# A change to a kernel

A Trainium2 kernel in Tile for eight cores. Each change is traced through the code before it is run; then its result is given, and at the end why.

## The inputs

From the reference program:

~~~python
D_MODEL = 1024
BATCH = 1
SEQ = 1024
DEPTH = 1
ATT_HEAD_DIM = 64
ATT_HEADS = (D_MODEL // 2) // ATT_HEAD_DIM
ATT_W = ATT_HEADS * ATT_HEAD_DIM
IDX_HEADS = 4
IDX_DIM = 64
TOPK_MAX = 256
Q_BLOCK = 128
HG_KDIM = 128
HG_VDIM = 128
HG_HEADS = (D_MODEL // 2) // HG_VDIM
HG_W = HG_HEADS * HG_VDIM
HG_CHUNK = 64
MIX_W = ATT_W + HG_W
D_FF = 4 * D_MODEL
ROPE_THETA = 10000.0
ALPHA = (2.0 * DEPTH) ** 0.25
BETA = (8.0 * DEPTH) ** -0.25
LN_EPS = 1e-5
RMS_EPS = 1e-6
SPLIT_SIZES = (ATT_W, ATT_W, ATT_W,
               IDX_HEADS * IDX_DIM, IDX_DIM, IDX_HEADS,
               HG_HEADS * HG_KDIM, HG_HEADS * HG_KDIM,
               HG_W, HG_W)
N_IN_COLS = sum(SPLIT_SIZES)
kernel_name = "hymba_dsa_hgrn2_deepnorm"
_drawn_inputs = setup_float32
def setup_float32(seed: int = 0) -> dict:
    key = jax.random.key(0)
    ks = jax.random.split(key, 12)
    f32 = jnp.float32
    x = jax.random.normal(ks[0], (BATCH, SEQ, D_MODEL), f32)
    w_in = jax.random.normal(ks[1], (DEPTH, D_MODEL, N_IN_COLS), f32) * D_MODEL ** -0.5
    w_o = jax.random.normal(ks[2], (DEPTH, MIX_W, D_MODEL), f32) * (MIX_W ** -0.5 * BETA)
    lb_logits = jax.random.normal(ks[3], (DEPTH + 1, HG_HEADS, HG_KDIM), f32) * 0.5
    hg_norm_g = 1.0 + 0.02 * jax.random.normal(ks[4], (DEPTH, HG_HEADS, HG_VDIM), f32)
    ln1_g = 1.0 + 0.02 * jax.random.normal(ks[5], (DEPTH, D_MODEL), f32)
    ln1_b = 0.02 * jax.random.normal(ks[6], (DEPTH, D_MODEL), f32)
    w_up = jax.random.normal(ks[7], (DEPTH, D_MODEL, D_FF), f32) * D_MODEL ** -0.5
    w_down = jax.random.normal(ks[8], (DEPTH, D_FF, D_MODEL), f32) * (D_FF ** -0.5 * BETA)
    ln2_g = 1.0 + 0.02 * jax.random.normal(ks[9], (DEPTH, D_MODEL), f32)
    ln2_b = 0.02 * jax.random.normal(ks[10], (DEPTH, D_MODEL), f32)
    return {"x": x, "w_in": w_in, "w_o": w_o, "lb_logits": lb_logits, "hg_norm_g": hg_norm_g,
            "ln1_g": ln1_g, "ln1_b": ln1_b, "w_up": w_up, "w_down": w_down,
            "ln2_g": ln2_g, "ln2_b": ln2_b}
def setup_float32(seed=0):
    import zlib
    import numpy as np
    out = dict(_drawn_inputs(seed))
    spreads = {}
    factors = {}
    for name, (base, spread) in spreads.items():
        noise = np.random.default_rng([zlib.crc32(name.encode()), seed]).standard_normal(out[name].shape)
        drawn = base * np.exp(spread * noise) if base else spread * noise
        out[name] = __import__('jax').numpy.asarray(drawn.astype(out[name].dtype))
    for name, factor in factors.items():
        out[name] = (out[name] * factor).astype(out[name].dtype)
    return out
def setup_inputs():
    return {k: jnp.asarray(v).astype(jnp.bfloat16) for k, v in setup_float32(0).items()}
~~~

## The kernel

This version passes the check below. Parts that the changes do not touch are left out, as marked.

~~~python
import numpy as np
from ml_dtypes import bfloat16 as BFN
import concourse.bass as bass
from concourse import mybir
from concourse.alu_op_type import AluOpType as alu
from concourse.dve_ops import TENSOR_ADD_SAT
AF = mybir.ActivationFunctionType
BF = mybir.dt.bfloat16
F32 = mybir.dt.float32
AX = mybir.AxisListType
ET = mybir.EngineType
ALL = [list(range(8))]
K1, K2 = 7, 7
SB = float(2.0 ** 100)
W2 = 1.25
ALPHA = float(2.0 ** 0.25)
def input_shard_spec():
    return {"x": (None, ("core_a", "core_b", "hbm"), None)}
def _consts():
    pos = np.arange(1024, dtype=np.float32)
    inv = np.power(np.float32(10000.0), -np.arange(32, dtype=np.float32) / np.float32(32))
    ang = pos[:, None] * inv[None, :]
    cos, sin = np.cos(ang), np.sin(ang)
# ... lines 24 to 26 left out
    offs = []
    for n, w in ((K1, 1.0), (K2, W2)):
        for _ in range(n):
            w = w / 2.0
            offs += [-255.5, 0.5 * w, -0.5 * w]
    offs = np.tile(np.array(offs, np.float32), (1024, 1))
    tab = np.concatenate([cos, sin, m, offs], axis=1).astype(np.float32)
    idx = np.arange(1024, dtype=np.float32)
    cm = np.where(idx[None, :] <= pos[:, None], np.float32(0.0), np.float32(-1e18)).astype(BFN)
    tri = (np.arange(128)[:, None] <= np.arange(128)[None, :]).astype(np.float32)
# ... lines 37 to 42 left out
def kernel(tc, ins, outs):
    nc = tc.nc
    V, A, P, T, S = nc.vector, nc.scalar, nc.gpsimd, nc.tensor, nc.sync
    tab_np, cm_np, id_np, misc_np = _consts()
    tab_d = nc.inline_tensor(tab_np, "tabc")
    cm_d = nc.inline_tensor(cm_np, "cmaskc")
# ... lines 49 to 54 left out
    with tc.sbuf_pool(name="wts", bufs=1) as wp, tc.sbuf_pool(name="act", bufs=1) as sp, \
            tc.sbuf_pool(name="rot", bufs=2) as rp, tc.sbuf_pool(name="prb", bufs=3) as ap, \
            tc.tile_pool(name="psb", bufs=2, space=bass.MemoryType.PSUM) as pb, \
            tc.tile_pool(name="psm", bufs=2, space=bass.MemoryType.PSUM) as pm, \
            tc.tile_pool(name="pst", bufs=2, space=bass.MemoryType.PSUM) as pt, \
            tc.manual_schedule(engines={ET.PE, ET.Activation, ET.DVE, ET.Pool, ET.SP}):
        def sync_dep(a, b, why):
            tc.add_manual_dep(a.ins, b.ins.name,
                              mybir.DependencyInfo(mybir.DependencyClass.Sync, mybir.DependencyReason.DATA), reason=why)
        def wload(name, tag, c0, n=512):
            wt = wp.tile([128, 8, n], BF, name=name, tag=tag)
            d = S.dma_start(out=wt[:], in_=w_in[:, :, c0:c0 + n])
            return wt, d
        x_sb = sp.tile([128, 1024], BF, name="x_sb")
        A.dma_start(out=x_sb[:], in_=ins["x"][0])
        idb = sp.tile([128, 128], BF, name="idb")
        A.dma_start(out=idb[:], in_=id_d[:, :])
        w_idx = wp.tile([128, 8, 324], BF, name="w_idx", tag="w_idx")
        A.dma_start(out=w_idx[:], in_=w_in[:, :, 1536:1860])
        pid = S.partition_id()
        A.preload_act_table_set("natural_log_exp_and_others")
        tab = sp.tile([128, 72 + 3 * (K1 + K2)], F32, name="tab")
        S.dma_start(out=tab[:], in_=tab_d[bass.ds(pid * 128, 128), :])
        sm8 = sp.tile([24, 128], BF, name="sm8")
        S.dma_start(out=sm8[0:8, :], in_=ins["lb_logits"].rearrange("l h k -> (l h) k"))
        S.dma_start(out=sm8[8:16, :], in_=ins["ln1_g"][0].rearrange("(k p) -> k p", p=128))
        S.dma_start(out=sm8[16:24, :], in_=ins["ln1_b"][0].rearrange("(k p) -> k p", p=128))
        w_f, _ = wload("w_f", "u3", 2372)
        w_k, _ = wload("w_k", "u0", 512)
        cos, sin, mcol = tab[:, 0:32], tab[:, 32:64], tab[:, 64:72]
        ones = sp.tile([128, 1], BF, name="ones")
        P.memset(ones[:], 1.0)
        t0 = sp.tile([128, 2], F32, name="t0")
        P.memset(t0[:, 0:1], 0.5)
        P.memset(t0[:, 1:2], 0.0)
        epsr = sp.tile([128, 2], F32, name="epsr")
        P.memset(epsr[:, 0:1], 1e-6)
        P.memset(epsr[:, 1:2], 1e-5)
        kx = sp.tile([128, 4, 640], BF, name="kx")
        P.memset(kx[:], 0.0)
        om = sp.tile([128, 8], F32, name="om")
        P.tensor_scalar(out=om[:], in0=mcol, scalar1=-1.0, scalar2=1.0, op0=alu.mult, op1=alu.add)
        def transposes(t, src, n, o=0):
            for i in range(n):
                T.transpose(t[:, o + i, :], src[:, i * 128:(i + 1) * 128], idb[:])
        def tps():
            return pt.tile([128, 8, 128], BF, name="tp")
        warm = sp.tile([128, 512], BF, name="warm", tag="z0")
        V.memset(warm[:], 0.0)
        def warmup(n):
            w_ps = pm.tile([128, 512], F32, name="mm")
            for i in range(n):
                T.matmul(w_ps[:], warm[:, 0:128], warm[:], start=(i == 0), stop=(i == n - 1))
        warmup(6)
        xt_ps = tps()
        transposes(xt_ps, x_sb, 8)
        xT = sp.tile([128, 8, 128], BF, name="xT", tag="xT")
        V.tensor_copy(xT[:], xt_ps[:])
        def rope(eng, dst, src, nh, tmp1, tmp2):
            s4 = src.rearrange("p (h t d) -> p h t d", t=2, d=32)
            a4 = tmp1.rearrange("p (h t d) -> p h t d", t=2, d=32)
            b4 = tmp2.rearrange("p (h t d) -> p h t d", t=2, d=32)
            d4 = dst.rearrange("p (h t d) -> p h t d", t=2, d=32)
            c4 = cos.unsqueeze(1).unsqueeze(1).to_broadcast([128, nh, 2, 32])
            s3 = sin.unsqueeze(1).to_broadcast([128, nh, 32])
            eng.tensor_tensor(out=a4, in0=s4, in1=c4, op=alu.mult)
            eng.tensor_tensor(out=b4[:, :, 0, :], in0=s4[:, :, 1, :], in1=s3, op=alu.mult)
            eng.tensor_tensor(out=b4[:, :, 1, :], in0=s4[:, :, 0, :], in1=s3, op=alu.mult)
            eng.tensor_tensor(out=d4[:, :, 0, :], in0=a4[:, :, 0, :], in1=b4[:, :, 0, :], op=alu.subtract)
            eng.tensor_tensor(out=d4[:, :, 1, :], in0=a4[:, :, 1, :], in1=b4[:, :, 1, :], op=alu.add)
        def proj_rows(w, n=512):
            ps = pm.tile([128, 512], F32, name="mm")
            for k in range(8):
                T.matmul(ps[:, 0:n], xT[:, k, :], w[:, k, :], start=(k == 0), stop=(k == 7))
            return ps
        def proj_cols(w):
            ps = pm.tile([128, 512], F32, name="mm")
            for h in range(4):
                for k in range(8):
                    T.matmul(ps[:, h * 128:(h + 1) * 128], w[:, k, h * 128:(h + 1) * 128], xT[:, k, :],
                             start=(k == 0), stop=(k == 7))
            return ps
        def allgather(dst, src, stream=None, before=None):
            with tc.collective(replica_groups=ALL, shared_outs=[dst], sems=1, stream=stream) as cc:
                (recv,) = cc.sems
                if before:
                    before()
                inc = cc.remote_dma_broadcast_einops(dst, src, remote_sem=recv, repeat="R p f -> S p R f")
                cc.wait_inc(recv, inc, acquire=[dst])
        ix_ps = proj_rows(w_idx, 324)
        ixr = sp.tile([128, 384], BF, name="ixr")
        r1 = sp.tile([128, 320], F32, name="r1", tag="h1")
        r2 = sp.tile([128, 320], F32, name="r2", tag="h2")
        rope(V, ixr[:, 256:320], ix_ps[:, 256:320], 1, r1[:, 256:320], r2[:, 256:320])
        V.tensor_copy(ixr[:, 320:384], ixr[:, 256:320])
        it_ps = tps()
        T.transpose(it_ps[:, 2, :], ixr[:, 256:384], idb[:])
        ik_mine = sp.tile([128, 128], BF, name="ik_mine")
        V.tensor_copy(ik_mine[:], it_ps[:, 2, :])
        ik_all = sp.tile([128, 8, 128], BF, name="ik_all", tag="key")
        allgather(ik_all[:], ik_mine[:])
        rope(V, ixr[:, 0:256], ix_ps[:, 0:256], 4, r1[:, 0:256], r2[:, 0:256])
        iw = sp.tile([128, 4], F32, name="iw")
        V.tensor_copy(iw[:], ix_ps[:, 320:324])
        iq_ps = tps()
        transposes(iq_ps, ixr, 2)
        iqT = sp.tile([128, 2, 128], BF, name="iqT")
        A.copy(iqT[:], iq_ps[:, 0:2, :])
        T.transpose(iq_ps[:, 4, 0:24], sm8[:], idb[0:24, 0:24])
        smT = sp.tile([128, 24], F32, name="smT")
        V.tensor_copy(smT[:], iq_ps[:, 4, 0:24])
        lb = sp.tile([128, 8], F32, name="lb")
        V.tensor_tensor(out=lb[:, 0:4], in0=smT[:, 4:8], in1=smT[:, 0:4], op=alu.subtract)
        A.activation(out=lb[:, 4:8], in_=lb[:, 0:4], func=AF.Exp)
        V.tensor_scalar(out=lb[:, 4:8], in0=lb[:, 4:8], scalar1=1.0, scalar2=None, op0=alu.add)
        V.reciprocal(out=lb[:, 0:4], in_=lb[:, 4:8])
        V.tensor_scalar(out=lb[:, 4:8], in0=lb[:, 0:4], scalar1=-1.0, scalar2=1.0, op0=alu.mult, op1=alu.add)
        f_ps = pm.tile([128, 512], F32, name="mm")
        def f_proj(h, ks):
            for k in ks:
                T.matmul(f_ps[:, h * 128:(h + 1) * 128], w_f[:, k, h * 128:(h + 1) * 128], xT[:, k, :],
                         start=(k == 0), stop=(k == 7))
        acc = sp.tile([128, 1024], F32, name="acc", tag="acc")
        for h in range(4):
            lg = pb.tile([128, 1024], F32, name="big")
            hs = (h % 2) * 64
            for c in range(2):
                mm0 = T.matmul(lg[:, c * 512:(c + 1) * 512], iqT[hs:hs + 64, h // 2, :],
                               ik_all[hs:hs + 64, c * 4:(c + 1) * 4, :], start=True, stop=True)
                if h == 0 and c == 0:
                    cm = sp.tile([128, 1024], BF, name="cm", tag="cm")
                    d = S.dma_start(out=cm[:], in_=cm_d[bass.ds(pid * 128, 128), :])
                    sync_dep(d, mm0, "indexer gather first")
            if h == 0:
                V.tensor_scalar(out=acc[:], in0=lg[:], scalar1=0.0, scalar2=iw[:, 0:1], op0=alu.max, op1=alu.mult)
            else:
                rl = rp.tile([128, 1024], F32, name="rl", tag="rl")
                A.activation(out=rl[:], in_=lg[:], func=AF.Relu)
                V.scalar_tensor_tensor(out=acc[:], in0=rl[:], scalar=iw[:, h:h + 1], in1=acc[:], op0=alu.mult, op1=alu.add)
            if h == 1:
                f_proj(0, range(0, 4))
            if h == 2:
                f_proj(0, range(4, 8))
        for h in range(1, 4):
            f_proj(h, range(8))
        misc = sp.tile([128, 896], BF, name="misc")
        S.dma_start(out=misc[:], in_=misc_d[:, :])
        tri, reset, ahi, alo = misc[:, 0:128], misc[:, 128:640], misc[:, 640:768], misc[:, 768:896]
        w_v, _ = wload("w_v", "u1", 1024)
        w_hq, _ = wload("w_hq", "s0", 1860)
        w_q, _ = wload("w_q", "u2", 0)
        w_i, _ = wload("w_i", "s1", 2884)
        w_g, _ = wload("w_g", "s2", 3396)
        ng = sp.tile([128, 512], BF, name="ng")
        S.dma_start(out=ng[:], in_=ins["hg_norm_g"][0].rearrange("h v -> (h v)").partition_broadcast(128))
        wo_sb = wp.tile([128, 8, 1024], BF, name="wo_sb")
        ea = sp.tile([128, 512], F32, name="ea", tag="h1")
        A.activation(out=ea[:], in_=f_ps[:], func=AF.Relu, bias=40.0)
        A.activation(out=ea[:], in_=ea[:], func=AF.Exp, scale=-1.0, bias=40.0)
        l1 = sp.tile([128, 512], F32, name="l1", tag="h2")
        A.activation(out=l1[:], in_=ea[:], func=AF.Ln, bias=1.0)
        l2 = sp.tile([128, 512], F32, name="l2", tag="h3")
# ... lines 217 to 219 left out
        P.tensor_tensor(out=l2[:], in0=l2[:], in1=l1[:], op=alu.subtract)
        kv_mine = sp.tile([128, 1024], BF, name="kv_mine", tag="kvm")
        hold = {}
        km = sp.tile([128, 512], F32, name="km")
        q1 = sp.tile([128, 512], F32, name="q1", tag="h4")
        q2 = sp.tile([128, 512], F32, name="q2", tag="h5")
        kv_all = sp.tile([128, 8, 1024], BF, name="kv_all", tag="kvall")
        def make_kv():
            k_ps = proj_rows(w_k)
            k_sb = sp.tile([128, 512], F32, name="k_sb", tag="ksb")
            A.copy(k_sb[:], k_ps[:])
            A.activation(out=km[:], in_=l1[:], func=AF.Exp, scale=-1.0)
            v_ps = proj_rows(w_v)
            A.copy(kv_mine[:, 512:1024], v_ps[:])
            k_r = sp.tile([128, 512], BF, name="k_r", tag="kqr")
            rope(P, k_r[:], k_sb[:], 8, q1[:], q2[:])
            P.tensor_scalar(out=km[:], in0=km[:], scalar1=-1.0, scalar2=1.0, op0=alu.mult, op1=alu.add)
            hq_ps = proj_cols(w_hq)
            hold["hq"] = hq = sp.tile([128, 512], F32, name="hq", tag="h1")
            for h in range(4):
                sl = slice(h * 128, (h + 1) * 128)
                A.activation(out=hq[:, sl], in_=hq_ps[:, sl], func=AF.Copy, scale=lb[:, 4 + h:5 + h])
            kt_ps = tps()
            transposes(kt_ps, k_r, 4)
            A.copy(kv_mine[:, 0:512].rearrange("p (a b) -> p a b", a=4), kt_ps[:, 0:4, :])
        allgather(kv_all[:], kv_mine[:], before=make_kv)
        hq = hold["hq"]
        seen = sp.tile([1, 16], BF, name="seen")
        S.dma_start(out=seen[:, 0:8], in_=kv_all[0:1, 0, 0:8])
# ... lines 249 to 251 left out
        q_sb = sp.tile([128, 512], F32, name="q_sb", tag="ksb")
        A.copy(q_sb[:], qp_ps[:])
        cc_ = sp.tile([128, 512], F32, name="cc_", tag="h3b")
        edx = wp.tile([128, 1024], F32, name="edx", tag="w_idx")
        cmx, ed = edx[:, 0:512], edx[:, 512:1024]
        dl = sp.tile([128, 260], F32, name="dl")
        dl_all = sp.tile([128, 8, 260], F32, name="dl_all")
        hv = sp.tile([128, 512], BF, name="hv")
        qd = sp.tile([128, 512], BF, name="qd")
        qb = sp.tile([128, 512], BF, name="qb")
        q_r = sp.tile([128, 512], BF, name="q_r", tag="kqr")
        qT = sp.tile([128, 4, 128], BF, name="qT")
        atm = sp.tile([128, 512], BF, name="atm")
        gn = sp.tile([128, 512], F32, name="gn", tag="h2")
        def stage_scan():
# ... lines 267 to 274 left out
            rr = sp.tile([128, 4, 5], F32, name="rr")
# ... lines 276 to 278 left out
            ee = sp.tile([128, 4, 4, 4], F32, name="ee")
# ... lines 280 to 283 left out
            e0 = sp.tile([128, 4, 4], F32, name="e0")
            A.activation(out=e0[:], in_=rr[:, :, 0:4], func=AF.Exp)
            def make_dl():
                P.tensor_tensor(out=qd[:], in0=hq[:], in1=ed[:], op=alu.mult)
                kf = sp.tile([128, 4, 4, 32], BF, name="kf")
# ... lines 289 to 295 left out
                kfT = sp.tile([128, 4, 128], BF, name="kfT")
                A.copy(kfT[:], kft_ps[:, 0:4, :])
                dl_ps = pm.tile([128, 512], F32, name="mm")
# ... lines 299 to 313 left out
            gsb = sp.tile([128, 512], F32, name="gsb", tag="h1")
            gs = sp.tile([128, 512], F32, name="gs", tag="h3")
# ... lines 316 to 320 left out
            at_ps = pm.tile([128, 512], F32, name="mm")
# ... lines 322 to 327 left out
            P.tensor_tensor(out=gn[:], in0=gs[:], in1=ng[:], op=alu.mult)
        def stage_mask():
            V.tensor_tensor(out=atm[:].rearrange("p (h t) -> p h t", h=4), in0=hold["at"][:].rearrange("p (h t) -> p h t", h=4),
                            in1=tri.unsqueeze(1).to_broadcast([128, 4, 128]), op=alu.mult)
        st = sp.tile([128, 8], F32, name="st")
        am = sp.tile([128, 1024], F32, name="am", tag="am")
        V.tensor_reduce(out=st[:, 0:1], in_=acc[:], axis=AX.X, op=alu.min)
        V.tensor_tensor_reduce(out=am[:], in0=acc[:], in1=cm[:], scale=1.0, scalar=-1e30, op0=alu.add, op1=alu.max, accum_out=st[:, 1:2])
        V.tensor_scalar(out=st[:, 2:3], in0=st[:, 1:2], scalar1=st[:, 0:1], scalar2=1e-18, op0=alu.subtract, op1=alu.max)
        V.tensor_scalar(out=st[:, 3:4], in0=st[:, 2:3], scalar1=1.0 + 2.0 ** -6, scalar2=None, op0=alu.mult)
        V.reciprocal(out=st[:, 4:5], in_=st[:, 3:4])
        key = sp.tile([128, 1024], BF, name="key", tag="key")
        V.tensor_scalar(out=key[:], in0=am[:], scalar1=st[:, 0:1], scalar2=st[:, 4:5], op0=alu.subtract, op1=alu.mult)
        V.tensor_scalar(out=st[:, 5:6], in0=st[:, 0:1], scalar1=st[:, 4:5], scalar2=-1.0, op0=alu.mult, op1=alu.mult)
        A.activation(out=am[:], in_=am[:], func=AF.Identity, scale=st[:, 4:5], bias=st[:, 5:6])
        junk = sp.tile([128, 1024], BF, name="junk", tag="junk")
        cnt = sp.tile([128, K1 + K2 + 1], F32, name="cnt")
        fills = {2: stage_scan, K1 + 4: stage_mask}
        def bisect(tcur, w, n, base):
            for i in range(n):
                w = w / 2.0
                xab = rp.tile([128, 3], F32, name="xab")
                o = 72 + 3 * (base + i)
                V.tensor_scalar(out=xab[:], in0=tab[:, o:o + 3], scalar1=tcur, scalar2=None, op0=alu.add)
                V.tensor_scalar(out=junk[:], in0=key[:], scalar1=tcur, scalar2=None, op0=alu.is_ge, op1=alu.add,
                                accum_out=cnt[:, base + i:base + i + 1])
                tn = rp.tile([128, 1], F32, name="tn")
                V.custom_op(TENSOR_ADD_SAT, out=tn[:], in0=cnt[:, base + i:base + i + 1], in1=xab[:, 0:1], s0=xab[:, 1:2], s1=xab[:, 2:3])
                tcur = tn[:]
                if base + i in fills:
                    fills[base + i]()
            return tcur
        t1 = bisect(t0[:, 0:1], 1.0, K1, 0)
        cen = sp.tile([128, 1], F32, name="cen")
        V.tensor_scalar(out=cen[:], in0=t1, scalar1=-(2.0 ** -10), scalar2=None, op0=alu.add)
        key = sp.tile([128, 1024], BF, name="key2", tag="key2")
        V.tensor_scalar(out=key[:], in0=am[:], scalar1=cen[:], scalar2=128.0, op0=alu.subtract, op1=alu.mult)
        t3 = bisect(t0[:, 1:2], W2, K2, K1)
        wl = W2 / 2.0 ** K2
        st2 = sp.tile([128, 3], F32, name="st2")
        V.tensor_scalar(out=st2[:, 0:1], in0=t3, scalar1=0.5 * wl, scalar2=None, op0=alu.add)
        V.tensor_scalar(out=st2[:, 1:2], in0=t3, scalar1=-0.5 * wl, scalar2=None, op0=alu.add)
        gt = sp.tile([128, 1024], BF, name="gt", tag="key")
        V.tensor_scalar(out=gt[:], in0=key[:], scalar1=st2[:, 0:1], scalar2=None, op0=alu.is_ge, op1=alu.add,
                        accum_out=cnt[:, K1 + K2:K1 + K2 + 1])
        V.tensor_scalar(out=junk[:], in0=key[:], scalar1=st2[:, 1:2], scalar2=None, op0=alu.is_ge)
        eq = sp.tile([128, 1024], BF, name="eq", tag="cm")
        V.tensor_tensor(out=eq[:], in0=junk[:], in1=gt[:], op=alu.subtract)
        V.tensor_scalar(out=st[:, 7:8], in0=cnt[:, K1 + K2:K1 + K2 + 1], scalar1=-1.0, scalar2=256.0, op0=alu.mult, op1=alu.add)
        gts = sp.tile([128, 1024], BF, name="gts", tag="acc")
        A.activation(out=gts[:], in_=gt[:], func=AF.Copy, scale=SB, bias=-SB)
        cum = sp.tile([128, 1024], F32, name="cum", tag="am")
        V.tensor_tensor_scan(out=cum[:], data0=ones[:].to_broadcast([128, 1024]), data1=eq[:], initial=0.0, op0=alu.mult, op1=alu.add)
        mb = sp.tile([128, 1024], BF, name="mb")
        V.scalar_tensor_tensor(out=mb[:], in0=cum[:], scalar=st[:, 7:8], in1=eq[:], op0=alu.is_le, op1=alu.mult)
        V.scalar_tensor_tensor(out=mb[:], in0=mb[:], scalar=SB, in1=gts[:], op0=alu.mult, op1=alu.add)
        g2 = sp.tile([128, 4, 1024], BF, name="g2")
        for i, nme in enumerate(("ln1_g", "ln1_b", "ln2_g", "ln2_b")):
            S.dma_start(out=g2[:, i, :], in_=ins[nme][0].partition_broadcast(128))
        wus, wds = [], []
        slots = [("s3", "u3"), ("u0", "u1"), ("u2", "s0"), ("s1", "s2")]
        def ffn_load(n):
            if n == 4:
                both = sp.tile([128, 8192], BF, name="wx", tag="kvall")
                wu = both[:, 0:4096].rearrange("p (k f) -> p k f", k=8)
                wd = both[:, 4096:8192].rearrange("p (k f) -> p k f", k=4)
            else:
                su, sd = slots[n if n < 4 else n - 5]
                wu = wp.tile([128, 8, 512], BF, name=f"wu{n}", tag=su)[:]
                wd = wp.tile([128, 4, 1024], BF, name=f"wd{n}", tag=sd)[:]
            S.dma_start(out=wu, in_=w_up[:, :, n * 512:(n + 1) * 512])
            S.dma_start(out=wd, in_=w_dn[:, n * 4:(n + 1) * 4])
            wus.append(wu)
            wds.append(wd)
        for n in range(4):
            ffn_load(n)
        mix = sp.tile([128, 1024], BF, name="mix", tag="kvm")
        mixT = sp.tile([128, 4, 128], BF, name="mixT", tag="xT")
        def stage_state():
            dpr = sp.tile([128, 8, 4], F32, name="dpr")
            P.tensor_tensor(out=dpr[:], in0=dl_all[:, :, 256:260], in1=mcol.unsqueeze(2).to_broadcast([128, 8, 4]), op=alu.mult)
            P.tensor_tensor(out=dpr[:], in0=dpr[:], in1=om[:].unsqueeze(2).to_broadcast([128, 8, 4]), op=alu.add)
            wsc = sp.tile([128, 8, 4], F32, name="wsc")
            P.memset(wsc[:, 6, :], 1.0)
            for c in range(5, -1, -1):
                P.tensor_tensor(out=wsc[:, c, :], in0=wsc[:, c + 1, :], in1=dpr[:, c + 1, :], op=alu.mult)
            P.tensor_tensor(out=wsc[:, 0:7, :], in0=wsc[:, 0:7, :], in1=mcol[:, 0:7].unsqueeze(2).to_broadcast([128, 7, 4]), op=alu.mult)
            s_ps = pm.tile([128, 512], F32, name="mm")
            for c in range(7):
                uc = rp.tile([128, 512], BF, name="uc", tag="hr")
                P.tensor_tensor(out=uc[:].rearrange("p (h v) -> p h v", h=4), in0=dl_all[:, c, 0:256].bitcast(BF).rearrange("p (h v) -> p h v", h=4),
                                in1=wsc[:, c, :].unsqueeze(2).to_broadcast([128, 4, 128]), op=alu.mult)
                T.matmul(s_ps[:], idb[:], uc[:], start=(c == 0), stop=(c == 6))
            s_in = sp.tile([128, 512], BF, name="s_in")
            A.copy(s_in[:], s_ps[:])
            ho_ps = pm.tile([128, 512], F32, name="mm")
            for h in range(4):
                sl = slice(h * 128, (h + 1) * 128)
                T.matmul(ho_ps[:, sl], atm[:, sl], hv[:, sl], start=True, stop=False)
                T.matmul(ho_ps[:, sl], qb[:, sl], s_in[:, sl], start=False, stop=True)
            ms = sp.tile([128, 4], F32, name="ms")
            jk = sp.tile([128, 512], BF, name="jk", tag="kqr")
            for h in range(4):
                sl = slice(h * 128, (h + 1) * 128)
                A.activation(out=jk[:, sl], in_=ho_ps[:, sl], func=AF.Square, accum_out=ms[:, h:h + 1])
            A.activation(out=ms[:], in_=ms[:], func=AF.Ln, scale=1.0 / 128, bias=epsr[:, 0:1])
            A.activation(out=ms[:], in_=ms[:], func=AF.Exp, scale=-0.5)
            hraw = sp.tile([128, 512], F32, name="hraw", tag="h5")
            for h in range(4):
                sl = slice(h * 128, (h + 1) * 128)
                A.activation(out=hraw[:, sl], in_=ho_ps[:, sl], func=AF.Copy, scale=ms[:, h:h + 1])
            P.tensor_tensor(out=mix[:, 512:1024], in0=hraw[:], in1=gn[:], op=alu.mult)
        stage_state()
        o_ps = pm.tile([128, 512], F32, name="mm")
        nmx = sp.tile([128, 8], F32, name="nmx")
        smx = sp.tile([128, 8], F32, name="smx")
        rs = sp.tile([128, 8], F32, name="rs")
        pks, pts = {}, {}
        y_ps = None
        def qk(h):
            hs = (h % 2) * 64
            s_ = pb.tile([128, 1024], F32, name="big")
            for c in range(2):
                T.matmul(s_[:, c * 512:(c + 1) * 512], qT[hs:hs + 64, h // 2, :],
                         kv_all[hs:hs + 64, c * 4:(c + 1) * 4, (h // 2) * 128:(h // 2 + 1) * 128], start=True, stop=True)
            sn = rp.tile([128, 1024], F32, name="sn", tag="rl")
            V.tensor_tensor_reduce(out=sn[:], in0=s_[:], in1=mb[:], scale=-0.125, scalar=3e38, op0=alu.add, op1=alu.min,
                                   accum_out=nmx[:, h:h + 1])
            p_ = ap.tile([128, 1024], BF, name="p_")
            A.activation(out=p_[:], in_=sn[:], func=AF.Exp, scale=-1.0, bias=nmx[:, h:h + 1], accum_out=smx[:, h:h + 1])
            pks[h] = p_
        def ptrans(h):
            tp = tps()
            transposes(tp, pks[h], 8)
            pT = rp.tile([128, 8, 128], BF, name="pT")
            if h % 2 == 0:
                V.tensor_copy(pT[:], tp[:])
            else:
                A.copy(pT[:], tp[:])
            pts[h] = pT
        def pv(h):
            for r in range(8):
                T.matmul(o_ps[:, h * 64:(h + 1) * 64], pts[h][:, r, :], kv_all[:, r, 512 + h * 64:512 + (h + 1) * 64],
                         start=(r == 0), stop=(r == 7))
            if h % 2:
                j = h // 2
                V.reciprocal(out=rs[:, h - 1:h + 1], in_=smx[:, h - 1:h + 1])
                V.tensor_tensor(out=mix[:, j * 128:(j + 1) * 128].rearrange("p (h d) -> p h d", h=2),
                                in0=o_ps[:, j * 128:(j + 1) * 128].rearrange("p (h d) -> p h d", h=2),
                                in1=rs[:, h - 1:h + 1].unsqueeze(2).to_broadcast([128, 2, 64]), op=alu.mult)
        def ymm(lhsT, w2, start=False, stop=False):
            for c in range(2):
                T.matmul(y_ps[:, c * 512:(c + 1) * 512], lhsT, w2(c), start=start, stop=stop)
        def wo_k(k):
            return lambda c: wo_sb[:, k, c * 512:(c + 1) * 512]
        mixT_h = sp.tile([128, 4, 128], BF, name="mixT_h", tag="x1T0")
        def mix_chunk(j, eng):
            tp = tps()
            T.transpose(tp[:, 0, :], mix[:, j * 128:(j + 1) * 128], idb[:])
            if eng is V:
                V.tensor_copy(mixT[:, j, :], tp[:, 0, :])
            else:
                A.copy(mixT[:, j, :], tp[:, 0, :])
        mh_ps = None
        for s in range(11):
            if s < 8:
                qk(s)
            if s == 8:
                y_ps = pb.tile([128, 1024], F32, name="big")
                ymm(ahi, lambda c: x_sb[:, c * 512:(c + 1) * 512], start=True)
                ymm(alo, lambda c: x_sb[:, c * 512:(c + 1) * 512])
            if 2 <= s <= 9:
                ptrans(s - 2)
            if s == 6:
# ... lines 502 to 504 left out
            if s == 8:
                for k in range(4, 8):
# ... lines 507 to 509 left out
        for j in range(4):
            mix_chunk(j, V if j == 3 else A)
            ymm(mixT[:, j, :], wo_k(j), stop=(j == 3))
        for n in range(4, 8):
            ffn_load(n)
        def ln_stats(ps):
            bst = rp.tile([128, 2, 6], F32, name="bst")
            for c in range(2):
                V.bn_stats(out=bst[:, c, :], in_=ps[:, c * 512:(c + 1) * 512])
            mv = rp.tile([128, 4], F32, name="mv")
            V.bn_aggr(out=mv[:, 0:2], in_=bst[:])
            V.tensor_scalar(out=mv[:, 3:4], in0=mv[:, 0:1], scalar1=-1.0, scalar2=None, op0=alu.mult)
            A.activation(out=mv[:, 2:3], in_=mv[:, 1:2], func=AF.Ln, bias=epsr[:, 1:2])
            A.activation(out=mv[:, 2:3], in_=mv[:, 2:3], func=AF.Exp, scale=-0.5)
            A.activation(out=mv[:, 3:4], in_=mv[:, 3:4], func=AF.Copy, scale=mv[:, 2:3])
            return mv
        def ln_norm(z, ps, mv):
            A.activation(out=z[0][:], in_=ps[:, 0:512], func=AF.Identity, scale=mv[:, 2:3], bias=mv[:, 3:4])
            V.tensor_scalar(out=z[1][:], in0=ps[:, 512:1024], scalar1=mv[:, 2:3], scalar2=mv[:, 3:4], op0=alu.mult, op1=alu.add)
        mv1 = ln_stats(y_ps)
        z1 = [sp.tile([128, 512], BF, name=f"z1{c}", tag=f"z{c}") for c in range(2)]
        ln_norm(z1, y_ps, mv1)
        x1Ts = []
        for c in (1, 0):
            zt_ps = tps()
            transposes(zt_ps, z1[c], 4)
            xt = sp.tile([128, 4, 128], BF, name=f"x1T{c}", tag=f"x1T{c}")
# ... lines 537 to 543 left out
        x1 = sp.tile([128, 1024], BF, name="x1", tag="key2")
# ... lines 545 to 548 left out
        d_ps = pb.tile([128, 1024], F32, name="big")
        h2s = {}
        def up(n):
            h_ps = pm.tile([128, 512], F32, name="mm")
            for f in range(4):
                for k in range(8):
                    T.matmul(h_ps[:, f * 128:(f + 1) * 128], wus[n][:, k, f * 128:(f + 1) * 128], x1Ts[k // 4][:, k % 4, :],
                             start=(k == 0), stop=(k == 7))
            hr = rp.tile([128, 4, 128], BF, name="hr", tag="hr")
            A.activation(out=hr[:].rearrange("p a b -> p (a b)"), in_=h_ps[:], func=AF.Relu)
            h2 = rp.tile([128, 4, 128], BF, name="h2")
            V.tensor_tensor(out=h2[:], in0=hr[:], in1=hr[:], op=alu.mult)
            h2s[n] = h2
        def down(n):
            for f in range(4):
                for c in range(2):
                    T.matmul(d_ps[:, c * 512:(c + 1) * 512], h2s[n][:, f, :], wds[n][:, f, c * 512:(c + 1) * 512],
                             start=(n == 0 and f == 0), stop=(n == 7 and f == 3))
        up(0)
        for n in range(1, 8):
            up(n)
            down(n - 1)
            if n == 4:
                for a in (ahi, alo):
                    for c in range(2):
                        T.matmul(d_ps[:, c * 512:(c + 1) * 512], a, x1[:, c * 512:(c + 1) * 512], start=False, stop=False)
        down(7)
        mv2 = ln_stats(d_ps)
        z2 = [sp.tile([128, 512], BF, name=f"z2{c}", tag=f"z{c}") for c in range(2)]
        ln_norm(z2, d_ps, mv2)
        yo = sp.tile([128, 1024], BF, name="yo", tag="junk")
# ... lines 580 to 583 left out
        y_all = sp.tile([128, 8, 1024], BF, name="y_all", tag="kvall")
        allgather(y_all[:], yo[:], stream="out")
        S.dma_start(out=outs[0][0].rearrange("(r p) f -> p r f", p=128), in_=y_all[:])
~~~

## The check

Each version is built for the chip and then run in the instruction-level simulator with its race detector on. The run must end, and the outputs must be finite and agree with the reference within bounds. A version can fail by a data race, a semaphore race, a deadlock, NaN or inf, wrong values, a read of memory that it has not written, or a refusal by the build. The simulator fills memory that was never written with NaN and refuses most reads of bytes that still belong to an earlier tile. Tile gives a tile its slot at its first write; tiles of one tag take their slots in the order in which the code first writes them, while other ready work may be reordered; a deadlock over slots is found when the kernel is built.

## Change 1, to the kernel above

~~~diff
--- before.py
+++ after.py
@@ -3,7 +3,6 @@
 import concourse.bass as bass
 from concourse import mybir
 from concourse.alu_op_type import AluOpType as alu
-from concourse.dve_ops import TENSOR_ADD_SAT
 AF = mybir.ActivationFunctionType
 BF = mybir.dt.bfloat16
 F32 = mybir.dt.float32
@@ -24,13 +23,7 @@
     m = np.zeros((1024, 8), np.float32)
     for c in range(8):
         m[c * 128:(c + 1) * 128, :c] = 1.0
-    offs = []
-    for n, w in ((K1, 1.0), (K2, W2)):
-        for _ in range(n):
-            w = w / 2.0
-            offs += [-255.5, 0.5 * w, -0.5 * w]
-    offs = np.tile(np.array(offs, np.float32), (1024, 1))
-    tab = np.concatenate([cos, sin, m, offs], axis=1).astype(np.float32)
+    tab = np.concatenate([cos, sin, m], axis=1).astype(np.float32)
     idx = np.arange(1024, dtype=np.float32)
     cm = np.where(idx[None, :] <= pos[:, None], np.float32(0.0), np.float32(-1e18)).astype(BFN)
     tri = (np.arange(128)[:, None] <= np.arange(128)[None, :]).astype(np.float32)
@@ -73,13 +66,12 @@
         A.dma_start(out=w_idx[:], in_=w_in[:, :, 1536:1860])
         pid = S.partition_id()
         A.preload_act_table_set("natural_log_exp_and_others")
-        tab = sp.tile([128, 72 + 3 * (K1 + K2)], F32, name="tab")
+        tab = sp.tile([128, 72], F32, name="tab")
         S.dma_start(out=tab[:], in_=tab_d[bass.ds(pid * 128, 128), :])
         sm8 = sp.tile([24, 128], BF, name="sm8")
         S.dma_start(out=sm8[0:8, :], in_=ins["lb_logits"].rearrange("l h k -> (l h) k"))
         S.dma_start(out=sm8[8:16, :], in_=ins["ln1_g"][0].rearrange("(k p) -> k p", p=128))
         S.dma_start(out=sm8[16:24, :], in_=ins["ln1_b"][0].rearrange("(k p) -> k p", p=128))
-        w_f, _ = wload("w_f", "u3", 2372)
         w_k, _ = wload("w_k", "u0", 512)
         cos, sin, mcol = tab[:, 0:32], tab[:, 32:64], tab[:, 64:72]
         ones = sp.tile([128, 1], BF, name="ones")
@@ -102,12 +94,16 @@
         warm = sp.tile([128, 512], BF, name="warm", tag="z0")
         V.memset(warm[:], 0.0)
         def warmup(n):
-            w_ps = pm.tile([128, 512], F32, name="mm")
+            w_ps = pt.tile([128, 512], F32, name="wps", tag="tp")
             for i in range(n):
                 T.matmul(w_ps[:], warm[:, 0:128], warm[:], start=(i == 0), stop=(i == n - 1))
+        ik_all = sp.tile([128, 8, 128], BF, name="ik_all", tag="key")
+        ik_cc = tc.collective(replica_groups=ALL, shared_outs=[ik_all[:]], sems=1)
+        cc = ik_cc.__enter__()
         warmup(6)
         xt_ps = tps()
         transposes(xt_ps, x_sb, 8)
+        warmup(2)
         xT = sp.tile([128, 8, 128], BF, name="xT", tag="xT")
         V.tensor_copy(xT[:], xt_ps[:])
         def rope(eng, dst, src, nh, tmp1, tmp2):
@@ -142,6 +138,7 @@
                 inc = cc.remote_dma_broadcast_einops(dst, src, remote_sem=recv, repeat="R p f -> S p R f")
                 cc.wait_inc(recv, inc, acquire=[dst])
         ix_ps = proj_rows(w_idx, 324)
+        warmup(2)
         ixr = sp.tile([128, 384], BF, name="ixr")
         r1 = sp.tile([128, 320], F32, name="r1", tag="h1")
         r2 = sp.tile([128, 320], F32, name="r2", tag="h2")
@@ -150,9 +147,19 @@
         it_ps = tps()
         T.transpose(it_ps[:, 2, :], ixr[:, 256:384], idb[:])
         ik_mine = sp.tile([128, 128], BF, name="ik_mine")
-        V.tensor_copy(ik_mine[:], it_ps[:, 2, :])
-        ik_all = sp.tile([128, 8, 128], BF, name="ik_all", tag="key")
-        allgather(ik_all[:], ik_mine[:])
+        sent = V.tensor_copy(ik_mine[:], it_ps[:, 2, :])
+        ik_inc = cc.remote_dma_broadcast_einops(ik_all[:], ik_mine[:], remote_sem=cc.sems[0], repeat="R p f -> S p R f")
+        cc.wait_inc(cc.sems[0], ik_inc, acquire=[ik_all[:]])
+        ik_cc.__exit__(None, None, None)
+        w_f, d = wload("w_f", "u3", 2372)
+        sync_dep(d, sent, "indexer gather first")
+        cm = sp.tile([128, 1024], BF, name="cm", tag="cm")
+        S.dma_start(out=cm[:], in_=cm_d[bass.ds(pid * 128, 128), :])
+        k_ps = pm.tile([128, 512], F32, name="mm")
+        def k_proj(ks):
+            for k in ks:
+                T.matmul(k_ps[:], xT[:, k, :], w_k[:, k, :], start=(k == 0), stop=(k == 7))
+        k_proj(range(0, 5))
         rope(V, ixr[:, 0:256], ix_ps[:, 0:256], 4, r1[:, 0:256], r2[:, 0:256])
         iw = sp.tile([128, 4], F32, name="iw")
         V.tensor_copy(iw[:], ix_ps[:, 320:324])
@@ -161,6 +168,7 @@
         iqT = sp.tile([128, 2, 128], BF, name="iqT")
         A.copy(iqT[:], iq_ps[:, 0:2, :])
         T.transpose(iq_ps[:, 4, 0:24], sm8[:], idb[0:24, 0:24])
+        k_proj(range(5, 8))
         smT = sp.tile([128, 24], F32, name="smT")
         V.tensor_copy(smT[:], iq_ps[:, 4, 0:24])
         lb = sp.tile([128, 8], F32, name="lb")
@@ -169,38 +177,39 @@
         V.tensor_scalar(out=lb[:, 4:8], in0=lb[:, 4:8], scalar1=1.0, scalar2=None, op0=alu.add)
         V.reciprocal(out=lb[:, 0:4], in_=lb[:, 4:8])
         V.tensor_scalar(out=lb[:, 4:8], in0=lb[:, 0:4], scalar1=-1.0, scalar2=1.0, op0=alu.mult, op1=alu.add)
-        f_ps = pm.tile([128, 512], F32, name="mm")
-        def f_proj(h, ks):
-            for k in ks:
-                T.matmul(f_ps[:, h * 128:(h + 1) * 128], w_f[:, k, h * 128:(h + 1) * 128], xT[:, k, :],
-                         start=(k == 0), stop=(k == 7))
+        k_r = sp.tile([128, 512], BF, name="k_r", tag="kqr")
+        q1 = sp.tile([128, 512], F32, name="q1", tag="h4")
+        q2 = sp.tile([128, 512], F32, name="q2", tag="h5")
+        rope(V, k_r[:], k_ps[:], 8, q1[:], q2[:])
         acc = sp.tile([128, 1024], F32, name="acc", tag="acc")
-        for h in range(4):
+        rls = {}
+        def logits(h):
             lg = pb.tile([128, 1024], F32, name="big")
             hs = (h % 2) * 64
             for c in range(2):
-                mm0 = T.matmul(lg[:, c * 512:(c + 1) * 512], iqT[hs:hs + 64, h // 2, :],
-                               ik_all[hs:hs + 64, c * 4:(c + 1) * 4, :], start=True, stop=True)
-                if h == 0 and c == 0:
-                    cm = sp.tile([128, 1024], BF, name="cm", tag="cm")
-                    d = S.dma_start(out=cm[:], in_=cm_d[bass.ds(pid * 128, 128), :])
-                    sync_dep(d, mm0, "indexer gather first")
-            if h == 0:
-                V.tensor_scalar(out=acc[:], in0=lg[:], scalar1=0.0, scalar2=iw[:, 0:1], op0=alu.max, op1=alu.mult)
+                T.matmul(lg[:, c * 512:(c + 1) * 512], iqT[hs:hs + 64, h // 2, :],
+                         ik_all[hs:hs + 64, c * 4:(c + 1) * 4, :], start=True, stop=True)
+            if h == 1:
+                V.tensor_scalar(out=acc[:], in0=lg[:], scalar1=0.0, scalar2=iw[:, 1:2], op0=alu.max, op1=alu.mult)
             else:
-                rl = rp.tile([128, 1024], F32, name="rl", tag="rl")
-                A.activation(out=rl[:], in_=lg[:], func=AF.Relu)
-                V.scalar_tensor_tensor(out=acc[:], in0=rl[:], scalar=iw[:, h:h + 1], in1=acc[:], op0=alu.mult, op1=alu.add)
-            if h == 1:
-                f_proj(0, range(0, 4))
-            if h == 2:
-                f_proj(0, range(4, 8))
-        for h in range(1, 4):
-            f_proj(h, range(8))
+                rls[h] = rp.tile([128, 1024], F32, name="rl", tag="rl")
+                A.activation(out=rls[h][:], in_=lg[:], func=AF.Relu)
+        def accumulate(h):
+            V.scalar_tensor_tensor(out=acc[:], in0=rls[h][:], scalar=iw[:, h:h + 1], in1=acc[:], op0=alu.mult, op1=alu.add)
+        logits(0)
+        logits(1)
+        accumulate(0)
+        kt_ps = tps()
+        transposes(kt_ps, k_r, 4)
+        logits(2)
+        accumulate(2)
+        logits(3)
+        accumulate(3)
+        f_ps = proj_cols(w_f)
+        w_v, _ = wload("w_v", "u1", 1024)
         misc = sp.tile([128, 896], BF, name="misc")
         S.dma_start(out=misc[:], in_=misc_d[:, :])
         tri, reset, ahi, alo = misc[:, 0:128], misc[:, 128:640], misc[:, 640:768], misc[:, 768:896]
-        w_v, _ = wload("w_v", "u1", 1024)
         w_hq, _ = wload("w_hq", "s0", 1860)
         w_q, _ = wload("w_q", "u2", 0)
         w_i, _ = wload("w_i", "s1", 2884)
@@ -221,27 +230,18 @@
         kv_mine = sp.tile([128, 1024], BF, name="kv_mine", tag="kvm")
         hold = {}
         km = sp.tile([128, 512], F32, name="km")
-        q1 = sp.tile([128, 512], F32, name="q1", tag="h4")
-        q2 = sp.tile([128, 512], F32, name="q2", tag="h5")
         kv_all = sp.tile([128, 8, 1024], BF, name="kv_all", tag="kvall")
         def make_kv():
-            k_ps = proj_rows(w_k)
-            k_sb = sp.tile([128, 512], F32, name="k_sb", tag="ksb")
-            A.copy(k_sb[:], k_ps[:])
+            A.copy(kv_mine[:, 0:512].rearrange("p (a b) -> p a b", a=4), kt_ps[:, 0:4, :])
             A.activation(out=km[:], in_=l1[:], func=AF.Exp, scale=-1.0)
             v_ps = proj_rows(w_v)
             A.copy(kv_mine[:, 512:1024], v_ps[:])
-            k_r = sp.tile([128, 512], BF, name="k_r", tag="kqr")
-            rope(P, k_r[:], k_sb[:], 8, q1[:], q2[:])
             P.tensor_scalar(out=km[:], in0=km[:], scalar1=-1.0, scalar2=1.0, op0=alu.mult, op1=alu.add)
             hq_ps = proj_cols(w_hq)
             hold["hq"] = hq = sp.tile([128, 512], F32, name="hq", tag="h1")
             for h in range(4):
                 sl = slice(h * 128, (h + 1) * 128)
                 A.activation(out=hq[:, sl], in_=hq_ps[:, sl], func=AF.Copy, scale=lb[:, 4 + h:5 + h])
-            kt_ps = tps()
-            transposes(kt_ps, k_r, 4)
-            A.copy(kv_mine[:, 0:512].rearrange("p (a b) -> p a b", a=4), kt_ps[:, 0:4, :])
         allgather(kv_all[:], kv_mine[:], before=make_kv)
         hq = hold["hq"]
         seen = sp.tile([1, 16], BF, name="seen")
@@ -339,20 +339,20 @@
         key = sp.tile([128, 1024], BF, name="key", tag="key")
         V.tensor_scalar(out=key[:], in0=am[:], scalar1=st[:, 0:1], scalar2=st[:, 4:5], op0=alu.subtract, op1=alu.mult)
         V.tensor_scalar(out=st[:, 5:6], in0=st[:, 0:1], scalar1=st[:, 4:5], scalar2=-1.0, op0=alu.mult, op1=alu.mult)
-        A.activation(out=am[:], in_=am[:], func=AF.Identity, scale=st[:, 4:5], bias=st[:, 5:6])
         junk = sp.tile([128, 1024], BF, name="junk", tag="junk")
         cnt = sp.tile([128, K1 + K2 + 1], F32, name="cnt")
-        fills = {2: stage_scan, K1 + 4: stage_mask}
+        def stage_am():
+            A.activation(out=am[:], in_=am[:], func=AF.Identity, scale=st[:, 4:5], bias=st[:, 5:6])
+        fills = {1: stage_scan, 3: stage_am}
         def bisect(tcur, w, n, base):
             for i in range(n):
                 w = w / 2.0
-                xab = rp.tile([128, 3], F32, name="xab")
-                o = 72 + 3 * (base + i)
-                V.tensor_scalar(out=xab[:], in0=tab[:, o:o + 3], scalar1=tcur, scalar2=None, op0=alu.add)
                 V.tensor_scalar(out=junk[:], in0=key[:], scalar1=tcur, scalar2=None, op0=alu.is_ge, op1=alu.add,
                                 accum_out=cnt[:, base + i:base + i + 1])
+                sg = rp.tile([128, 1], F32, name="sg")
+                V.tensor_scalar(out=sg[:], in0=cnt[:, base + i:base + i + 1], scalar1=256.0, scalar2=w, op0=alu.is_ge, op1=alu.mult)
                 tn = rp.tile([128, 1], F32, name="tn")
-                V.custom_op(TENSOR_ADD_SAT, out=tn[:], in0=cnt[:, base + i:base + i + 1], in1=xab[:, 0:1], s0=xab[:, 1:2], s1=xab[:, 2:3])
+                V.scalar_tensor_tensor(out=tn[:], in0=sg[:], scalar=-0.5 * w, in1=tcur, op0=alu.add, op1=alu.add)
                 tcur = tn[:]
                 if base + i in fills:
                     fills[base + i]()
@@ -415,11 +415,21 @@
             s_ps = pm.tile([128, 512], F32, name="mm")
             for c in range(7):
                 uc = rp.tile([128, 512], BF, name="uc", tag="hr")
-                P.tensor_tensor(out=uc[:].rearrange("p (h v) -> p h v", h=4), in0=dl_all[:, c, 0:256].bitcast(BF).rearrange("p (h v) -> p h v", h=4),
-                                in1=wsc[:, c, :].unsqueeze(2).to_broadcast([128, 4, 128]), op=alu.mult)
+                src = dl_all[:, c, 0:256].bitcast(BF).rearrange("p (h v) -> p h v", h=4)
+                if c % 2 == 0:
+                    P.tensor_tensor(out=uc[:].rearrange("p (h v) -> p h v", h=4), in0=src,
+                                    in1=wsc[:, c, :].unsqueeze(2).to_broadcast([128, 4, 128]), op=alu.mult)
+                else:
+                    for h in range(4):
+                        A.activation(out=uc[:, h * 128:(h + 1) * 128], in_=src[:, h, :], func=AF.Copy, scale=wsc[:, c, h:h + 1])
                 T.matmul(s_ps[:], idb[:], uc[:], start=(c == 0), stop=(c == 6))
+                warmup(2)
+            hold["s_ps"] = s_ps
+        def stage_mask_ho():
+            s_ps = hold["s_ps"]
             s_in = sp.tile([128, 512], BF, name="s_in")
             A.copy(s_in[:], s_ps[:])
+            stage_mask()
             ho_ps = pm.tile([128, 512], F32, name="mm")
             for h in range(4):
                 sl = slice(h * 128, (h + 1) * 128)
@@ -437,8 +447,6 @@
                 sl = slice(h * 128, (h + 1) * 128)
                 A.activation(out=hraw[:, sl], in_=ho_ps[:, sl], func=AF.Copy, scale=ms[:, h:h + 1])
             P.tensor_tensor(out=mix[:, 512:1024], in0=hraw[:], in1=gn[:], op=alu.mult)
-        stage_state()
-        o_ps = pm.tile([128, 512], F32, name="mm")
         nmx = sp.tile([128, 8], F32, name="nmx")
         smx = sp.tile([128, 8], F32, name="smx")
         rs = sp.tile([128, 8], F32, name="rs")
@@ -475,12 +483,13 @@
                 V.tensor_tensor(out=mix[:, j * 128:(j + 1) * 128].rearrange("p (h d) -> p h d", h=2),
                                 in0=o_ps[:, j * 128:(j + 1) * 128].rearrange("p (h d) -> p h d", h=2),
                                 in1=rs[:, h - 1:h + 1].unsqueeze(2).to_broadcast([128, 2, 64]), op=alu.mult)
-        def ymm(lhsT, w2, start=False, stop=False):
-            for c in range(2):
-                T.matmul(y_ps[:, c * 512:(c + 1) * 512], lhsT, w2(c), start=start, stop=stop)
         def wo_k(k):
             return lambda c: wo_sb[:, k, c * 512:(c + 1) * 512]
         mixT_h = sp.tile([128, 4, 128], BF, name="mixT_h", tag="x1T0")
+        ys = []
+        def ymm(lhsT, w2, start=False, stop=False):
+            for c in range(2):
+                T.matmul(ys[c][:, 0:512], lhsT, w2(c), start=start, stop=stop)
         def mix_chunk(j, eng):
             tp = tps()
             T.transpose(tp[:, 0, :], mix[:, j * 128:(j + 1) * 128], idb[:])
@@ -488,34 +497,43 @@
                 V.tensor_copy(mixT[:, j, :], tp[:, 0, :])
             else:
                 A.copy(mixT[:, j, :], tp[:, 0, :])
-        mh_ps = None
+        stage_state()
+        stage_mask_ho()
+        o_ps = pm.tile([128, 512], F32, name="mm")
         for s in range(11):
             if s < 8:
                 qk(s)
-            if s == 8:
-                y_ps = pb.tile([128, 1024], F32, name="big")
-                ymm(ahi, lambda c: x_sb[:, c * 512:(c + 1) * 512], start=True)
-                ymm(alo, lambda c: x_sb[:, c * 512:(c + 1) * 512])
+            if s == 1:
+                warmup(8)
             if 2 <= s <= 9:
                 ptrans(s - 2)
-            if s == 6:
+            if s == 2:
                 mh_ps = tps()
                 transposes(mh_ps, mix[:, 512:1024], 4)
                 A.copy(mixT_h[:], mh_ps[:, 0:4])
             if s == 8:
+                for c in range(2):
+                    y_ = pb.tile([128, 1024], F32, name="yps", tag="big")
+                    ys.append(y_)
+                ymm(ahi, lambda c: x_sb[:, c * 512:(c + 1) * 512], start=True)
+                ymm(alo, lambda c: x_sb[:, c * 512:(c + 1) * 512])
                 for k in range(4, 8):
                     ymm(mixT_h[:, k - 4, :], wo_k(k))
             if s >= 3:
                 pv(s - 3)
-        for j in range(4):
-            mix_chunk(j, V if j == 3 else A)
-            ymm(mixT[:, j, :], wo_k(j), stop=(j == 3))
+            if s >= 5 and s % 2 == 1 and s < 10:
+                mix_chunk((s - 5) // 2, A)
+            if s == 9:
+                for j in range(3):
+                    ymm(mixT[:, j, :], wo_k(j))
+        mix_chunk(3, V)
+        ymm(mixT[:, 3, :], wo_k(3), stop=True)
         for n in range(4, 8):
             ffn_load(n)
         def ln_stats(ps):
             bst = rp.tile([128, 2, 6], F32, name="bst")
             for c in range(2):
-                V.bn_stats(out=bst[:, c, :], in_=ps[:, c * 512:(c + 1) * 512])
+                V.bn_stats(out=bst[:, c, :], in_=ps[c][:, 0:512])
             mv = rp.tile([128, 4], F32, name="mv")
             V.bn_aggr(out=mv[:, 0:2], in_=bst[:])
             V.tensor_scalar(out=mv[:, 3:4], in0=mv[:, 0:1], scalar1=-1.0, scalar2=None, op0=alu.mult)
@@ -524,11 +542,12 @@
             A.activation(out=mv[:, 3:4], in_=mv[:, 3:4], func=AF.Copy, scale=mv[:, 2:3])
             return mv
         def ln_norm(z, ps, mv):
-            A.activation(out=z[0][:], in_=ps[:, 0:512], func=AF.Identity, scale=mv[:, 2:3], bias=mv[:, 3:4])
-            V.tensor_scalar(out=z[1][:], in0=ps[:, 512:1024], scalar1=mv[:, 2:3], scalar2=mv[:, 3:4], op0=alu.mult, op1=alu.add)
-        mv1 = ln_stats(y_ps)
+            A.activation(out=z[0][:], in_=ps[0][:, 0:512], func=AF.Identity, scale=mv[:, 2:3], bias=mv[:, 3:4])
+            V.tensor_scalar(out=z[1][:], in0=ps[1][:, 0:512], scalar1=mv[:, 2:3], scalar2=mv[:, 3:4], op0=alu.mult, op1=alu.add)
+        mv1 = ln_stats(ys)
+        warmup(14)
         z1 = [sp.tile([128, 512], BF, name=f"z1{c}", tag=f"z{c}") for c in range(2)]
-        ln_norm(z1, y_ps, mv1)
+        ln_norm(z1, ys, mv1)
         x1Ts = []
         for c in (1, 0):
             zt_ps = tps()
@@ -541,12 +560,13 @@
                 else:
                     A.activation(out=xt[:, k, :], in_=zt_ps[:, k, :], func=AF.Identity, scale=g_, bias=b_)
             x1Ts.insert(0, xt)
+        warmup(4)
         x1 = sp.tile([128, 1024], BF, name="x1", tag="key2")
         for c in range(2):
             sl = slice(c * 512, (c + 1) * 512)
             V.tensor_tensor(out=x1[:, sl], in0=z1[c][:], in1=g2[:, 0, sl], op=alu.mult)
             V.tensor_tensor(out=x1[:, sl], in0=x1[:, sl], in1=g2[:, 1, sl], op=alu.add)
-        d_ps = pb.tile([128, 1024], F32, name="big")
+        ds = [pb.tile([128, 1024], F32, name="dps", tag="big") for _ in range(2)]
         h2s = {}
         def up(n):
             h_ps = pm.tile([128, 512], F32, name="mm")
@@ -562,7 +582,7 @@
         def down(n):
             for f in range(4):
                 for c in range(2):
-                    T.matmul(d_ps[:, c * 512:(c + 1) * 512], h2s[n][:, f, :], wds[n][:, f, c * 512:(c + 1) * 512],
+                    T.matmul(ds[c][:, 0:512], h2s[n][:, f, :], wds[n][:, f, c * 512:(c + 1) * 512],
                              start=(n == 0 and f == 0), stop=(n == 7 and f == 3))
         up(0)
         for n in range(1, 8):
@@ -571,11 +591,11 @@
             if n == 4:
                 for a in (ahi, alo):
                     for c in range(2):
-                        T.matmul(d_ps[:, c * 512:(c + 1) * 512], a, x1[:, c * 512:(c + 1) * 512], start=False, stop=False)
+                        T.matmul(ds[c][:, 0:512], a, x1[:, c * 512:(c + 1) * 512], start=False, stop=False)
         down(7)
-        mv2 = ln_stats(d_ps)
+        mv2 = ln_stats(ds)
         z2 = [sp.tile([128, 512], BF, name=f"z2{c}", tag=f"z{c}") for c in range(2)]
-        ln_norm(z2, d_ps, mv2)
+        ln_norm(z2, ds, mv2)
         yo = sp.tile([128, 1024], BF, name="yo", tag="junk")
         for c in (1, 0):
             sl = slice(c * 512, (c + 1) * 512)
~~~

### Trace

1. The diff in order.
- `_consts`, `tab`: the `offs` columns go; `tab` becomes [128, 72].
- `w_f` load moves behind the indexer send, with a manual dependency on `sent`.
- `warmup` moves from pool `pm` tag "mm" to pool `pt` tag "tp"; new calls: 2, 2, 2 per state trip, 8, 14, 4.
- Indexer collective opened early and closed by hand; `cm` loaded earlier.
- `k_proj` split 5+3; `rope` for k moves to V from PSUM; `logits`/`accumulate` reorder the heads; `f_ps = proj_cols(w_f)`.
- `make_kv` keeps only the copy of `kt_ps`, the v projection and hq.
- Bisection without the custom op; `stage_am`; `stage_scan` at fill 1; `stage_mask` moved into `stage_mask_ho`.
- State loop: odd chunks of `uc` on A.
- `ys` and `ds`: two "big" tiles each, 512 columns used; `mix_chunk` moved into the loop.

2. `tab` columns. The remaining readers are `tab[:, 0:32]`, `32:64`, `64:72`. cos 32 + sin 32 + m 8 = 72, so the width fits. No printed reader of column 72 or above remains.

3. PSUM banks. "big" is [128,1024] F32 = 4 KiB = 2 banks, times 2 = 4. "mm" is 1 bank times 2 = 2. "tp" is 8*128*2 bytes = 2 KiB = 1 bank times 2 = 2. The total is 8; the new "wps" is 512*4 = 2 KiB in the same tag, so nothing grows.

4. wps1 takes slot 0, `xt_ps` 1, wps2 0 (after wps1), wps3 one that is free (the `xT` copy, which `proj_rows` already needs, is done), `it_ps` the other, `iq_ps` that of wps3, `kt_ps` that of `it_ps` after the `ik_mine` copy. `kt_ps` stays until the A copy at the head of `make_kv`; nothing printed before it takes two further tp tiles. The early part turns without a cycle.

5. "mm" slots at the start. `ix_ps` 0, `k_ps` 1, `f_ps` 0 after the `iw` copy, `v_ps` 1 after `rope` on V, `hq_ps` 0 after the Relu of `f_ps`. `k_proj(range(0, 5))` starts at k=0 and `range(5, 8)` stops at 7, in one bank; the transposes between go to another bank, so no `first_mm` touches the group.

6. Indexer heads. V order: head 1 overwrites `acc`, then `accumulate(0)`, 2, 3. "rl" has two buffers: `rls[0]`, `rls[2]`, then `rls[3]` in the slot of `rls[0]`, released by `accumulate(0)`. `logits(2)` takes `lg` 0's banks after A's Relu. The sum covers heads 0 to 3 with their own `iw` columns.

7. Does the hand-opened collective lose its wait? `__enter__` precedes, `cc.wait_inc(cc.sems[0], ik_inc, acquire=[ik_all[:]])` and `__exit__` follow the send; `ik_all` is first read after them. The same three calls as in `allgather`, with compute between as `before=make_kv` has. `w_f` on S waits for `sent` on V, which depends on `w_idx` (A queue) and `tab` (earlier on S). No loop.

8. Bisection. i=0: count >= 256 gives w=0.5, plus -0.25, plus t: a step of ±0.25. The last K1 trip has w=1/128, a step of ±1/256. The old form saturated count-255.5+t to t±0.5w, the same value. `stage_am` rewrites `am` after `key` was formed and before `key2`; order kept.

9. `at_ps` is now held until `stage_mask_ho`. With `at_ps` in one slot of "mm", `s_ps` takes the other, and `ho_ps` waits for `stage_mask` on V, which stands after `mb` and needs no later matmul. `o_ps` waits for the `s_in` copy. No cycle on the printed lines; part of `stage_scan` is left out.

10. `uc` on A: `src[:, h, :]` is [128,128] BF in SBUF, scale `wsc[:, c, h:h+1]` F32 [128,1]; legal for the ScalarE. "hr" alternates over two slots, each freed by its matmul.

11. Mixing. `mix_chunk` at s=5, 7, 9 takes j=0, 1, 2; `pv(1)`, `pv(3)`, `pv(5)` ran at s=4, 6, 8, so the columns exist. `ys` takes both "big" slots after `qk(7)` has been reduced on V; `ds` takes them after `ln_norm`. Both `ymm` accumulations start and stop once per bank.

12. Who still reads `warm`, and until when? It is written once: `warm = sp.tile([128, 512], BF, name="warm", tag="z0")`, pool `sp`, `bufs=1`. The other tiles of tag "z0" come from `z1 = [sp.tile([128, 512], BF, name=f"z1{c}", tag=f"z{c}") for c in range(2)]`, c=0, and `z2`. Before the change the only reader was `warmup(6)` at the start, so the slot was free long before `z1[0]`.

13. The calls now, in PE order near the end: `warmup(14)` after `ln_stats(ys)`; then `transposes(zt_ps, z1[c], 4)` for c=1 and c=0; then `warmup(4)`. `warmup(14)` precedes the first write of `z1[0]` and closes harmlessly. `warmup(4)` reads `warm[:, 0:128]` and `warm[:]` after it.

14. Following it: `z1[0]`'s first write is the A activation in `ln_norm`. It needs the single z0 slot, hence the release of `warm`. A tile's release depends on all its accessors, the four matmuls of `warmup(4)` included. Those matmuls stand on the PE behind the transposes of `z1[0]`, since `manual_schedule` names `ET.PE` and keeps its order. Those transposes read `z1[0]`, which the activation has not written. The ring is: activation -> release of `warm` -> `warmup(4)` -> transposes of `z1[0]` -> activation.

15. Could an edge of the ring be missing? No second buffer exists in `sp`, no re-memset of `warm` is added, and `warmup` closes over the one tile. The left-out lines 537 to 543 scale `zt_ps` into `xt`; the diff shows most of them and none alters the tag.

16. Weighing. The slot ring on "z0" is there on every schedule and is found when the kernel is built, ahead of any run-time fault. Everything else closed on the printed lines. Were `warm` released earlier despite its later readers, `warmup(4)` would instead read bytes of another tile; that is the less likely form. The forecast is a deadlock over the z0 slot.

Verdict before the run: it deadlocks (chance of passing: 4 in 100).

### Result

The version deadlocked.

~~~text
concourse.bass_interp.DeadlockException: Deadlock detected!
Tile y_all_1456 (needed by I-1458, InstRemoteDMABroadcastHostgenTriggerAnt from kernel.py::134) is waiting for a slot of tag 'kvall' of pool 'act' (bufs=1); all of that tag's slots are held by wx_999.
Tile z10_1038 (needed by I-1040, InstActivation from kernel.py::545) is waiting for a slot of tag 'z0' of pool 'act' (bufs=1); all of that tag's slots are held by warm_146.
Tile wu5_1002 (needed by I-1004, InstDMACopy from kernel.py::398) is waiting for a slot of tag 's3' of pool 'wts' (bufs=1); all of that tag's slots are held by wu0_621.
If the tiles on a line above must be live at the same time, raise bufs= for their tag or give some of them another tag.
Core 0, ins I-1005, InstDMACopy from kernel.py::399 deadlocked waiting for instruction I-1004, InstDMACopy from kernel.py::398 to start in instruction I-1005
Core 0, ins I-1008, InstDMACopy from kernel.py::398 deadlocked waiting for instruction I-1005, InstDMACopy from kernel.py::399 to start in instruction I-1008
Core 0, ins I-1009, InstDMACopy from kernel.py::399 deadlocked waiting for instruction I-1008, InstDMACopy from kernel.py::398 to start in instruction I-1009
Core 0, ins I-1012, InstDMACopy from kernel.py::398 deadlocked waiting for instruction I-1009, InstDMACopy from kernel.py::399 to start in instruction I-1012
Core 0, ins I-1048, InstActivation from kernel.py::561 deadlocked waiting for instruction I-1040, InstActivation from kernel.py::545 to start in instruction I-1048
Core 0, ins I-1049, InstActivation from kernel.py::561 deadlocked waiting for instruction I-1048, InstActivation from kernel.py::561 to start in instruction I-1049
Core 0, ins I-1050, InstActivation from kernel.py::561 deadlocked waiting for instruction I-1048, InstActivation from kernel.py::561 to start in instruction I-1050
Core 0, ins I-1051, InstActivation from kernel.py::561 deadlocked waiting for instruction I-1048, InstAc
~~~

## Trying a fix

Step 14 found this ring: `z10_1038`, needed by I-1040, waits for the `z0` slot held by `warm_146`. The `kvall` and `s3` lines follow from it. A repair can give `warmup(4)` another operand; resident `x_sb` takes no new SBUF, unlike a separate tag for `warm`.

~~~diff
--- before.py
+++ after.py
@@ -94,8 +94,8 @@
         warm = sp.tile([128, 512], BF, name="warm", tag="z0")
         V.memset(warm[:], 0.0)
-        def warmup(n):
+        def warmup(n, src=warm):
             w_ps = pt.tile([128, 512], F32, name="wps", tag="tp")
             for i in range(n):
-                T.matmul(w_ps[:], warm[:, 0:128], warm[:], start=(i == 0), stop=(i == n - 1))
+                T.matmul(w_ps[:], src[:, 0:128], src[:, 0:512], start=(i == 0), stop=(i == n - 1))
         ik_all = sp.tile([128, 8, 128], BF, name="ik_all", tag="key")
         ik_cc = tc.collective(replica_groups=ALL, shared_outs=[ik_all[:]], sems=1)
@@ -561,5 +561,5 @@
                     A.activation(out=xt[:, k, :], in_=zt_ps[:, k, :], func=AF.Identity, scale=g_, bias=b_)
             x1Ts.insert(0, xt)
-        warmup(4)
+        warmup(4, x_sb)
         x1 = sp.tile([128, 1024], BF, name="x1", tag="key2")
         for c in range(2):
~~~

The last reader of `warm` becomes `warmup(14)`, ahead of the transposes of `z1[0]`, so the activation can take the slot. `x_sb` is loaded at the start, has its own slot in the printed code and is never rewritten there; the matmul output is read by nobody. No buffer grows. The remaining risk is a fault behind the deadlock, in the left-out scan lines or the later feed-forward part, which the trace could not fully see. Chance of passing: 85 in 100.

The patched version passed the check.

The pass confirms that the ring over `z0` is gone and that no second fault stood behind it in the check; the patched version was not run on a chip. The patch cures the fault and keeps every `warmup` call. It gives up only the zero operand of `warmup(4)`, which now multiplies data from `x_sb` into a PSUM tile that nothing reads. By the code, a tag of its own for `warm` would also break the ring, for 1 KiB per partition.

## Why change 1 failed

The rule comes from the language's slot accounting: a tile keeps its slot until all its accessors are done, and tiles of a tag with one buffer take turns. A reader of the old tile must therefore not stand, in its engine's kept order, behind work that needs the next one. Before the change the early `warmup(6)` was the only reader of `warm` in the printed lines, so by them the slot was free long before `ln_norm`.

On a chip. The build stops while the instructions are being ordered, so no program exists and nothing reaches a chip.

The trace in hindsight. The forecast was right. Steps 12 to 14 decided it, and they hold. Two details elsewhere are wrong: step 1 says that `make_kv` keeps only the copy of `kt_ps`, the v projection and hq, but the two instructions on `km` stay as well; and step 15 says that the diff shows most of lines 537 to 543, but it shows only the last three of the seven. Neither bears on the forecast. The patched version's pass settles the doubts closed in steps 4, 5, 9 and 11 about the "tp", "mm" and "big" slots, and step 7's early opened collective, as far as the check goes. Step 9 rested partly on left-out lines of `stage_scan`, as it said, and step 15 in part on lines 537 to 543. The trace named no second fault; its alternative in step 16, a read of another tile's bytes, did not occur.

To carry over. When a change adds later calls of a helper that reads a tile in a shared tag, find the tile that takes its slot next (with bufs=1, the next tile of that tag) and check whether the new reader stands, in its engine's kept order, behind work that needs that next tile.
